# A change to a kernel

A Trainium2 kernel in Tile for eight cores. Each change is traced through the code before it is run; then its result is given, and at the end why.

## The inputs

From the reference program:

~~~python
D_MODEL = 2048
BATCH = 1
SEQ = 256
DEPTH = 1
SWA_Q_HEADS = 16
SWA_KV_HEADS = 2
SWA_HEAD_DIM = 64
SWA_WINDOW = 128
GDN_HEADS = 4
GDN_HEAD_DIM = 128
GDN_CONV = 4
GDN_CHUNK = 64
N_MEM = 256
XA_HEADS = 4
XA_HEAD_DIM = 128
D_FF = 4 * D_MODEL
N_BRANCH = 3
RMS_EPS = 1e-6
L2_EPS = 1e-6
SWA_Q_W = SWA_Q_HEADS * SWA_HEAD_DIM
SWA_KV_W = SWA_KV_HEADS * SWA_HEAD_DIM
GDN_W = GDN_HEADS * GDN_HEAD_DIM
XA_W = XA_HEADS * XA_HEAD_DIM
IN_SPLITS = (SWA_Q_W, SWA_KV_W, SWA_KV_W, 3 * GDN_W, GDN_HEADS, GDN_HEADS, GDN_W, XA_W, N_BRANCH * D_MODEL)
IN_WIDTH = sum(IN_SPLITS)
kernel_name = 'hybrid_swa_sink_gdn_memxattn_relu2_block'
_drawn_inputs = setup_float32
def setup_float32(seed: int = 0) -> dict:
    key = jax.random.key(0)
    ks = jax.random.split(key, 20)
    f32 = jnp.float32
    L, D = DEPTH, D_MODEL
    def nrm(k, shape, scale):
        return jax.random.normal(k, shape, f32) * scale
    x = nrm(ks[0], (BATCH, SEQ, D), 1.0)
    mem = nrm(ks[1], (BATCH, N_MEM, D), 1.0)
    g_mix = 1.0 + nrm(ks[2], (L, D), 0.02)
    w_in = nrm(ks[3], (L, D, IN_WIDTH), D ** -0.5)
    sinks = nrm(ks[4], (L, SWA_Q_HEADS), 0.5)
    conv_w = nrm(ks[5], (L, GDN_CONV, 3 * GDN_W), GDN_CONV ** -0.5)
    a_log = jnp.log(jax.random.uniform(ks[6], (L, GDN_HEADS), f32, 1.0, 16.0))
    dt = jnp.exp(jax.random.uniform(ks[7], (L, GDN_HEADS), f32, math.log(1e-3), math.log(1e-1)))
    dt_bias = dt + jnp.log(-jnp.expm1(-dt))
    gdn_norm_w = 1.0 + nrm(ks[8], (L, GDN_HEAD_DIM), 0.02)
    g_mem = 1.0 + nrm(ks[9], (L, D), 0.02)
    w_mem_kv = nrm(ks[10], (L, D, 2 * XA_W), D ** -0.5)
    w_swa_up = nrm(ks[11], (L, SWA_Q_W, D), SWA_Q_W ** -0.5)
    w_gdn_up = nrm(ks[12], (L, GDN_W, D), GDN_W ** -0.5)
    w_xa_up = nrm(ks[13], (L, XA_W, D), XA_W ** -0.5)
    w_out = nrm(ks[14], (L, D, D), D ** -0.5)
    g_mlp = 1.0 + nrm(ks[15], (L, D), 0.02)
    w_mlp_in = nrm(ks[16], (L, D, D_FF), D ** -0.5)
    w_mlp_out = nrm(ks[17], (L, D_FF, D), D_FF ** -0.5)
    g_final = 1.0 + nrm(ks[18], (D,), 0.02)
    return {'x': x, 'mem': mem, 'g_mix': g_mix, 'w_in': w_in, 'sinks': sinks, 'conv_w': conv_w,
            'a_log': a_log, 'dt_bias': dt_bias, 'gdn_norm_w': gdn_norm_w, 'g_mem': g_mem,
            'w_mem_kv': w_mem_kv, 'w_swa_up': w_swa_up, 'w_gdn_up': w_gdn_up, 'w_xa_up': w_xa_up,
            'w_out': w_out, 'g_mlp': g_mlp, 'w_mlp_in': w_mlp_in, 'w_mlp_out': w_mlp_out,
            'g_final': g_final}
def setup_float32(seed=0):
    import zlib
    import numpy as np
    out = dict(_drawn_inputs(seed))
    spreads = {}
    factors = {'g_mix': 4.746,
     'sinks': 200.0,
     'gdn_norm_w': 23.003,
     'g_mem': 36.314,
     'g_mlp': 13.191,
     'g_final': 22.861}
    for name, (base, spread) in spreads.items():
        noise = np.random.default_rng([zlib.crc32(name.encode()), seed]).standard_normal(out[name].shape)
        drawn = base * np.exp(spread * noise) if base else spread * noise
        out[name] = __import__('jax').numpy.asarray(drawn.astype(out[name].dtype))
    for name, factor in factors.items():
        out[name] = (out[name] * factor).astype(out[name].dtype)
    return out
def setup_inputs():
    return {k: jnp.asarray(v).astype(jnp.bfloat16) for k, v in setup_float32(0).items()}
~~~

## The kernel

This version passes the check below. Parts that the changes do not touch are left out, as marked.

~~~python
import numpy as np
import ml_dtypes
import concourse.bass as bass
from concourse import mybir
from concourse.kernels.custom_comms.mesh import tile_mesh_einops_device
BF = mybir.dt.bfloat16
F32 = mybir.dt.float32
F32R = mybir.dt.float32r
OP = mybir.AluOpType
AF = mybir.ActivationFunctionType
GROUPS = [list(range(8))]
EPS = 1e-6
# ... lines 13 to 16 left out
def _consts():
    i = np.arange(128)
    part, free = i[:, None], i[None, :]
    ident = (part == free)
    kj = np.arange(256)[None, :]
    band = (kj > part) & (kj <= part + 128)
    same8, same64 = (part // 8) == (free // 8), (part // 64) == (free // 64)
    low = part > free
# ... lines 25 to 31 stand in the diff
    V, S, T, G, Y = nc.vector, nc.scalar, nc.tensor, nc.gpsimd, nc.sync
    pid = nc.partition_id()
    j2, hh, g4, i4 = pid // 2, pid % 2, pid // 4, pid % 4
# ... lines 35 to 37 left out
    w_in = ins["w_in"][0].rearrange("(k p) n -> p k n", p=128)
# ... lines 39 to 41 left out
    DEP = mybir.DependencyInfo(mybir.DependencyClass.Sync, mybir.DependencyReason.DATA)
    es = ExitStack()
    with es:
        P0 = es.enter_context(tc.sbuf_pool(name="persist", bufs=1))
        PW = es.enter_context(tc.sbuf_pool(name="wide", bufs=NW))
        pt_cm = tc.sbuf_pool(name="temps", bufs=1)
        PT = pt_cm.__enter__()
        PS = es.enter_context(tc.psum_pool(name="psum", bufs=1))
        def ps_mm(shape, name):
            return PS.tile(shape, F32, name=name, tag="mm", bufs=4)
        def ps_g(shape, name, dt=F32):
            return PS.tile(shape, dt, name=name, tag="g", bufs=2)
        def ps_t(shape, name, dt=BF):
            return PS.tile(shape, dt, name=name, tag="t", bufs=2)
        def wide(name, dt=BF):
            n = 4096 if dt == BF else 2048
            return PW.tile([128, n], dt, name=name, tag="w8")
        def act(o, i, f, **kw):
            return S.activation(o, i, f, **kw)
        def stt(o, a, s, b, op0, op1, **kw):
            return V.scalar_tensor_tensor(o, a, s, b, op0, op1, **kw)
        def exchange(o, i, name, **kw):
            tile_mesh_einops_device(tc, o, i, replica_groups=GROUPS, stream=name, **kw)
        bulk_q = []
        def bulk(o, i):
            d = Y.dma_start(out=o, in_=i)
            if len(bulk_q) >= DEPTH:
                tc.add_manual_dep(d.ins, bulk_q[-DEPTH].ins.name, DEP, reason="bounded loads in flight")
            bulk_q.append(d)
            return d
        def pk(n, w=128):
            return pack[:, 128 * n:128 * n + w]
        ident = P0.tile([128, 128], BF, name="ident")
# ... lines 75 to 78 left out
        Y.dma_start(out=xt[0], in_=ins["x"][0, 0:128])
        S.dma_start(out=vrow[0:16], in_=ins["g_mix"][0].rearrange("(k p) -> k p", p=128))
        S.dma_start(out=ident[:], in_=ident_d[:, :])
        Y.dma_start(out=xt[1], in_=ins["x"][0, 128:256])
# ... lines 83 to 87 left out
        for m in range(3):
            G.dma_start(out=vrow2[4 * m:4 * m + 4], in_=ins["conv_w"][0, :, bass.ds(512 * m + j2 * 128, 128)])
        G.dma_start(out=vrow2[12:13], in_=ins["gdn_norm_w"][0:1])
        G.dma_start(out=vrow2[13:15], in_=ins["g_mlp"][0, bass.ds(pid * 256, 256)].rearrange("(k p) -> k p", p=128))
# ... lines 92 to 102 stand in the diff
        for h in range(2):
            bulk(mt[h], ins["mem"][0, 128 * h:128 * h + 128])
# ... lines 105 to 121 stand in the diff
        G.tensor_copy(onesr[:], onesf[:])
        identf = P0.tile([128, 128], F32, name="identf")
        G.tensor_copy(identf[:], ident[:])
        upf = P0.tile([128, 128], F32, name="upf")
# ... lines 126 to 133 left out
        hmask = P0.tile([128, 2], F32, name="hmask")
# ... lines 135 to 137 left out
        rs = P0.tile([128, 4], F32, name="rs")
        ssm = P0.tile([128, 4], F32, name="ssm")
        kvr = wide("kvr", F32)[:].rearrange("p (r f) -> p r f", r=8)
        junk, junk2 = [kvr.rearrange("p r f -> p (r f)")[:, 1024 * i:1024 * i + 1024].bitcast(BF) for i in range(2)]
        def rstd(o, i, n):
            act(o, i, AF.Ln, scale=1.0 / n, bias=epsc[:, 0:1])
            act(o, o, AF.Exp, scale=-0.5)
        rbc = P0.tile([128, 2, 256], F32, name="rbc")
# ... lines 146 to 153 stand in the diff
            for h in range(2):
                V.tensor_scalar(d[:, h], identf[:], scale[:, h:h + 1], None, OP.mult)
                T.matmul(p[:, h], onesr[:], d[:, h], start=True, stop=True)
            V.tensor_copy(rbc[:, which], p[:].rearrange("p h f -> p (h f)"))
        mt_t = {}
        wkvf = wide("wkvf", F32R)[:].rearrange("p (k n) -> p k n", k=16)
        wqcf = wide("wqcf", F32R)[:].rearrange("p (k n) -> p k n", k=16)
        mr = [wide(f"mr{q}", F32R)[:].rearrange("p (k n) -> p k n", k=8) for q in range(2)]
        ET = mybir.EngineType
        with tc.manual_schedule(engines={ET.PE, ET.DVE, ET.Activation}):
# ... lines 164 to 177 left out
                    p = PS.tile([128, 8, 128], BF, name=f"xtp{h}{q}", tag="mm", bufs=4)
# ... lines 179 to 192 left out
            last_dve = V.tensor_copy(gs[:, 4:8], gs[:, 0:4])
            vps2 = ps_t([128, 48], "vps2", BF)
            last_pe = T.transpose(vps2[:, 0:15], vrow2[0:15], ident[0:15, 0:15])
            V.tensor_copy(vec[:, 32:47], vps2[:, 0:15])
        dg = PT.tile([128, 12, 128], BF, name="dg")
        with tc.issue_after(last_dve.ins):
            for c in range(12):
# ... lines 200 to 205 stand in the diff
                for c in range(4):
                    G.tensor_tensor(wd[:, 4 * c:4 * c + 4], wsrc[:, 4 * c:4 * c + 4],
                                    gv[:, 4 * c:4 * c + 4].unsqueeze(2).broadcast_to([128, 4, 128]), OP.mult)
# ... lines 209 to 252 stand in the diff
        for h in range(2):
            for k in range(16):
                if h + k == 0:
                    with tc.issue_after(last_pe.ins):
# ... lines 257 to 268 left out
                p = PS.tile([128, 8, 128], BF, name=f"mtp{h}{q}", tag="mm", bufs=4)
# ... lines 270 to 288 left out
        act(sc[:, 7:8], sc[:, 7:8], AF.Ln, bias=1.0)
        act(sc[:, 8:9], sc[:, 7:8], AF.Exp, scale=-1.0)
        beta = sc[:, 8:9]
# ... lines 292 to 298 stand in the diff
        row = PT.tile([128, 257], F32, name="row")
        V.tensor_copy(row[:], pgc[:])
# ... lines 301 to 317 left out
        act(e1r[:], row[:, 0:128], AF.Exp)
        act(sc[:, 9:10], gc, AF.Exp)
# ... lines 320 to 325 stand in the diff
                T.matmul(cv[:, m], dg[:, 4 * m + t], qk4[:, m, t:t + 128], start=t == 0, stop=t == 3)
        th = PT.tile([128, 3, 128], F32, name="th")
        act(th[:], cv[:], AF.Exp, scale=-1.0)
        act(th[:], th[:], AF.Ln, bias=1.0)
        act(th[:], th[:], AF.Exp, scale=-1.0)
        s2 = PT.tile([128, 3, 128], F32, name="s2")
# ... lines 332 to 360 stand in the diff
        qkh = PT.tile([128, 2, 128], F32R, name="qkh")
        V.tensor_tensor(qkh[:], s2[:, 0:2], rn[:], OP.mult)
        qh, kh = qkh[:, 0], qkh[:, 1]
# ... lines 364 to 370 stand in the diff
        def f32(t):
            return t.bitcast(F32)
        def double(n, A, Q, nf):
            pq2 = ps_g([128, 3, 128], f"dq{n}")
            T.matmul(pq2[:, 2], A[:, 0], A[:, 1], start=True, stop=True)
            T.matmul(pq2[:, 0], A[:, 1], Q[:, 0], start=True, stop=True)
            T.matmul(pq2[:, 1], Q[:, 0], A[:, 1], start=True, stop=True)
            fill(nf)
            b4 = PT.tile([128, 128], F32R, name=f"b4{n}")
            S.copy(b4[:], pq2[:, 2])
            Q1 = PT.tile([128, 2, 128], F32R, name=f"q1{n}")
            V.tensor_tensor(Q1[:], f32(Q[:]), pq2[:, 0:2], OP.add)
            pq4 = ps_g([128, 2, 128], f"dr{n}")
            T.matmul(pq4[:, 0], b4[:], Q1[:, 0], start=True, stop=True)
            T.matmul(pq4[:, 1], Q1[:, 0], b4[:], start=True, stop=True)
            fill(nf)
            Q2 = PT.tile([128, 2, 128], F32R, name=f"q2{n}")
            V.tensor_tensor(Q2[:], f32(Q1[:]), pq4[:], OP.add)
            return Q2
# ... lines 390 to 396 stand in the diff
        S.copy(A2[:], ps1[:])
# ... lines 398 to 408 stand in the diff
        T.transpose(pkv[:, 0], s2[:, 2], identf[:])
        T.transpose(pkv[:, 1], f32(kh), identf[:])
# ... lines 411 to 416 left out
        stt(qd[:], f32(qh), DSC, e1r[:], OP.mult, OP.mult)
        ps5 = ps_g([128, 4, 128], "ps5")
        T.matmul(ps5[:, 2], AB[:, 1], AB[:, 0], start=True, stop=True)
# ... lines 420 to 442 stand in the diff
        act(zt[:], qk4[:, 3, 3:131], AF.Exp, scale=-1.0)
        act(zt[:], zt[:], AF.Ln, bias=1.0)
# ... lines 445 to 451 stand in the diff
        V.tensor_copy(ssend[:], psl[:])
        srecv = PT.tile([128, 8, 128], BF, name="srecv")
        exchange(srecv[:], ssend[:], "state", repeat="R p f -> S p R f")
        def out_start(po, n):
            osq = PT.tile([128, 128], F32R, name=f"osq{n}")
            act(osq[:], po[:], AF.Square)
            oz = PT.tile([128, 128], F32, name=f"oz{n}")
            V.tensor_tensor(oz[:], po[:], zs[:], OP.mult)
# ... lines 460 to 470 stand in the diff
        T.matmul(po0[:], uw[:, 0], qkt[:], start=True, stop=True)
        o0 = out_start(po0, 0)
        pqw = ps_g([128, 128], "pqw")
# ... lines 474 to 480 stand in the diff
        pvt = ps_t([128, 2, 128], "pvt")
# ... lines 482 to 540 stand in the diff
        V.tensor_scalar(xst[:, 1:2], xst[:, 0:1], -XS, None, OP.mult)
        xp = PT.tile([128, 256], F32, name="xp")
        act(xp[:], psx[:], AF.Exp, scale=XS, bias=xst[:, 1:2], accum_out=xst[:, 2:3])
# ... lines 544 to 582 stand in the diff
            T.matmul(pso[r, 0:128], vt[:, 0], spt[:, 3 * a], start=True, stop=True)
            T.matmul(pso[r, 128:256], vt[:, 0], spt[:, 3 * a + 1], start=True, stop=False)
            T.matmul(pso[r, 128:256], vt[:, 1], spt[:, 3 * a + 2], start=False, stop=True)
# ... lines 586 to 592 stand in the diff
            for m in range(2):
                T.transpose(p[:, m], xo[:, h, 128 * m:128 * m + 128], ident[:])
            S.copy(xres[:, h], p[:])
        wmi = [wide(f"wmi{c}")[:].rearrange("p (k n) -> p k n", k=16) for c in range(4)]
        def load_wmi(piece, after):
            c, e = piece // 2, piece % 2
# ... lines 599 to 613 stand in the diff
            pa = ps_mm([128, 2, 128], f"pua{h}")
            pc = ps_t([128, 2, 128], f"puc{h}", F32)
            pb = ps_g([128, 2, 128], f"pub{h}")
            for m in range(2):
                c = slice(128 * m, 128 * m + 128)
                for k in range(4):
                    mb = T.matmul(pb[:, m], wup[:, 8 + k, c], gb[h][:, 2 * k + h], start=k == 0, stop=k == 3)
# ... lines 621 to 634 left out
            V.tensor_tensor(ta[:], tg[:, h, 0], pa[:], OP.mult)
            V.tensor_tensor(ms[:], tb[:], ta[:], OP.add)
            t = PL.tile([128, 8, 2, 128], BF, name=f"gm{h}")
# ... lines 638 to 644 stand in the diff
            p = ps_mm([128, 2, 128], f"pwo{h}")
            for m in range(2):
                for r in range(16):
                    mo = T.matmul(p[:, m], wout[:, r, 128 * m:128 * m + 128], gm[h][:, r // 2, r % 2], start=r == 0, stop=r == 15)
# ... lines 649 to 735 stand in the diff
~~~

## The check

Each version is built for the chip and then run in the instruction-level simulator with its race detector on. The run must end, and the outputs must be finite and agree with the reference within bounds. A version can fail by a data race, a semaphore race, a deadlock, NaN or inf, wrong values, a read of memory that it has not written, or a refusal by the build. The simulator fills memory that was never written with NaN and refuses most reads of bytes that still belong to an earlier tile. Tile gives a tile its slot at its first write; tiles of one tag take their slots in the order in which the code first writes them, while other ready work may be reordered; a deadlock over slots is found when the kernel is built.

## Change 1, to the kernel above

~~~diff
--- before.py
+++ after.py
@@ -25,7 +25,8 @@
     dup = (free % 64) == part
     pack = np.concatenate([part <= free, low & same8, (free > part) & same8, low & same64 & ~same8,
                            low & ~same64, same8, dup], axis=1).astype(np.float32)
-    pack = np.concatenate([pack, np.where(band, 0.0, -1e30)], axis=1)
+    bandm = np.where(band, 0.0, -1e30)
+    pack = np.concatenate([pack, bandm[:, 128:256], bandm], axis=1)
     return ident.astype(ml_dtypes.bfloat16), pack.astype(ml_dtypes.bfloat16)
 def kernel(tc, ins, outs):
     nc = tc.nc
@@ -92,11 +93,13 @@
         adt = P0.tile([128, 2], BF, name="adt")
         G.dma_start(out=adt[:, 0:1], in_=ins["a_log"][0:1, bass.ds(j2, 1)].broadcast_to([128, 1]))
         G.dma_start(out=adt[:, 1:2], in_=ins["dt_bias"][0:1, bass.ds(j2, 1)].broadcast_to([128, 1]))
+        sinkb = P0.tile([128, 2], BF, name="sinkb")
+        G.dma_start(out=sinkb[:], in_=ins["sinks"][0:1, bass.ds(pid * 2, 2)].broadcast_to([128, 2]))
         gmem = P0.tile([128, 16], BF, name="gmem")
         G.dma_start(out=gmem[:], in_=ins["g_mem"][0].rearrange("(p k) -> p k", k=16))
         wab = P0.tile([128, 16, 8], BF, name="wab")
         Y.dma_start(out=wab[:], in_=w_in[:, :, 2816:2824])
-        pack = P0.tile([128, 7 * 128 + 256], BF, name="pack")
+        pack = P0.tile([128, 7 * 128 + 384], BF, name="pack")
         Y.dma_start(out=pack[:], in_=pack_d[:, :])
         mt_w = wide("mt")
         mt = [mt_w[:, 2048 * h:2048 * h + 2048] for h in range(2)]
@@ -105,17 +108,10 @@
         wx = wide("wx")[:].rearrange("p (a k n) -> p a k n", a=2, k=16)
         wkv8, wqc = wx[:, 0], wx[:, 1]
         bulk(wkv8, ins["w_mem_kv"][0].rearrange("(p k) n -> p k n", k=16))
-        bulk(wqc, w_in[:, :, bass.ds(3336 + j2 * 128, 128)])
         ws = wide("ws")[:].rearrange("p (a k n) -> p a k n", a=2, k=16)
         wsq, wskv = ws[:, 0], ws[:, 1]
-        bulk(wsq, w_in[:, :, bass.ds(pid * 128, 128)])
-        bulk(wskv[:, :, 0:64], w_in[:, :, bass.ds(1024 + g4 * 64, 64)])
-        bulk(wskv[:, :, 64:128], w_in[:, :, bass.ds(1152 + g4 * 64, 64)])
-        xo = P0.tile([128, 2, 256], BF, name="xo")
-        for h in range(2):
-            G.dma_start(out=xo[:, h], in_=ins["x"][0, 128 * h:128 * h + 128, bass.ds(pid * 256, 256)])
-        sinkb = P0.tile([128, 2], BF, name="sinkb")
-        G.dma_start(out=sinkb[:], in_=ins["sinks"][0:1, bass.ds(pid * 2, 2)].broadcast_to([128, 2]))
+        gs = PT.tile([128, 8, 132], BF, name="gs")
+        G.memset(gs[:], 0.0)
         onesf = P0.tile([128, 128], F32, name="onesf")
         G.memset(onesf[:], 1.0)
         onesr = P0.tile([128, 128], F32R, name="onesr")
@@ -146,8 +142,6 @@
         vec = P0.tile([128, 48], F32, name="vec")
         xg = wide("xg")[:].rearrange("p (k n) -> p k n", k=16)
         xr = [wide(f"xr{q}", F32R)[:].rearrange("p (k n) -> p k n", k=8) for q in range(2)]
-        gs = PT.tile([128, 8, 132], BF, name="gs")
-        G.memset(gs[:], 0.0)
         def rowbcast(which, scale):
             p = ps_t([128, 2, 128], f"prb{which}", F32)
             d = P0.tile([128, 2, 128], F32R, name=f"diag{which}")
@@ -200,6 +194,32 @@
                 V.tensor_scalar(dg[:, c], ident[:], vec[:, 32 + c:33 + c], None, OP.mult)
         gr = PT.tile([128, 8, 132], BF, name="gr")
         exchange(gr[:], gs[:], "a2a", rearrange="R p S f -> S p R f")
+        wgate = [wide(f"wgate{b}")[:].rearrange("p (k n) -> p k n", k=16) for b in range(3)]
+        def load_gate(b, after=None):
+            for c in range(2):
+                d = bulk(wgate[b][:, 8 * c:8 * c + 8], w_in[:, 8 * c:8 * c + 8, bass.ds(3848 + 2048 * b + pid * 256, 256)])
+                if after is not None and c == 1:
+                    tc.add_manual_dep(d.ins, after.ins.name, DEP, reason="behind the exchange")
+        load_gate(0, last_dve)
+        bulk(wqc, w_in[:, :, bass.ds(3336 + j2 * 128, 128)])
+        bulk(wsq, w_in[:, :, bass.ds(pid * 128, 128)])
+        bulk(wskv[:, :, 0:64], w_in[:, :, bass.ds(1024 + g4 * 64, 64)])
+        bulk(wskv[:, :, 64:128], w_in[:, :, bass.ds(1152 + g4 * 64, 64)])
+        load_gate(1)
+        load_gate(2)
+        xo = P0.tile([128, 2, 256], BF, name="xo")
+        for h in range(2):
+            G.dma_start(out=xo[:, h], in_=ins["x"][0, 128 * h:128 * h + 128, bass.ds(pid * 256, 256)])
+        wup = wide("wup")[:].rearrange("p (k n) -> p k n", k=16)
+        kv = lambda n: ins[n][0].rearrange("(k p) n -> p k n", p=128)
+        bulk(wup[:, 0:8], kv("w_swa_up")[:, :, bass.ds(pid * 256, 256)])
+        bulk(wup[:, 12:16], kv("w_xa_up")[:, :, bass.ds(pid * 256, 256)])
+        bulk(wup[:, 8:12], kv("w_gdn_up")[:, :, bass.ds(pid * 256, 256)])
+        wout = wide("wout")[:].rearrange("p (k n) -> p k n", k=16)
+        for c in range(2):
+            bulk(wout[:, 8 * c:8 * c + 8], kv("w_out")[:, 8 * c:8 * c + 8, bass.ds(pid * 256, 256)])
+        gf = P0.tile([128, 256], BF, name="gf")
+        Y.dma_start(out=gf[:], in_=ins["g_final"][bass.ds(pid * 256, 256)].unsqueeze(0).broadcast_to([128, 256]))
         pool_anchor = [x for x in nc.cur_bb.bb.instructions if x.engine == ET.Pool][-1]
         with tc.issue_after(pool_anchor):
             for wd, wsrc, gv in ((wkvf, wkv8, gmem), (wqcf, wqc, vec)):
@@ -209,44 +229,29 @@
         with tc.issue_after(last_dve.ins):
             adf = PT.tile([128, 2], F32, name="adf")
             V.tensor_copy(adf[:], adt[:])
-            sk4 = PT.tile([128, 2, 2], F32, name="sk4")
-            V.tensor_copy(sk4[:], sinkb[:].unsqueeze(1).broadcast_to([128, 2, 2]))
-            for c in range(2):
-                stt(junk2[:, 0:1024], mt[1][:, 1024 * c:1024 * c + 1024], 1.0, mt[1][:, 1024 * c:1024 * c + 1024], OP.mult, OP.mult,
-                    accum_out=ssm[:, 2 + c:3 + c])
         with tc.issue_after(last_act.ins):
-            for c in range(2):
-                act(junk[:, 0:1024], mt[0][:, 1024 * c:1024 * c + 1024], AF.Square, accum_out=ssm[:, c:c + 1])
+            for c in range(4):
+                act(junk[:, 0:1024], mt[c // 2][:, 1024 * (c % 2):1024 * (c % 2) + 1024], AF.Square, accum_out=ssm[:, c:c + 1])
         V.tensor_tensor(ss[:, 2:4], ssm[:, 0:4:2], ssm[:, 1:4:2], OP.add)
         rstd(rs[:, 2:4], ss[:, 2:4], 2048)
-        wgate = []
-        for b in range(3):
-            wt = wide(f"wgate{b}")[:].rearrange("p (k n) -> p k n", k=16)
-            for c in range(2):
-                bulk(wt[:, 8 * c:8 * c + 8], w_in[:, 8 * c:8 * c + 8, bass.ds(3848 + 2048 * b + pid * 256, 256)])
-            wgate.append(wt)
-        wup = wide("wup")[:].rearrange("p (k n) -> p k n", k=16)
-        kv = lambda n: ins[n][0].rearrange("(k p) n -> p k n", p=128)
-        bulk(wup[:, 0:8], kv("w_swa_up")[:, :, bass.ds(pid * 256, 256)])
-        bulk(wup[:, 12:16], kv("w_xa_up")[:, :, bass.ds(pid * 256, 256)])
-        bulk(wup[:, 8:12], kv("w_gdn_up")[:, :, bass.ds(pid * 256, 256)])
-        wout = wide("wout")[:].rearrange("p (k n) -> p k n", k=16)
-        for c in range(2):
-            bulk(wout[:, 8 * c:8 * c + 8], kv("w_out")[:, 8 * c:8 * c + 8, bass.ds(pid * 256, 256)])
         queue = deque()
-        def fill(n):
-            while n > 0 and queue:
-                queue.popleft()()
-                n -= 1
+        def fill(t):
+            while t > 0 and queue:
+                cost, go = queue.popleft()
+                go()
+                t -= cost
         def fill_all():
-            fill(len(queue))
-        def later(mms, done):
-            for n, (o, a, b, st, sp_) in enumerate(mms):
-                def go(o=o, a=a, b=b, st=st, sp_=sp_, last=n == len(mms) - 1):
-                    T.matmul(o, a, b, start=st, stop=sp_)
-                    if last:
-                        done()
-                queue.append(go)
+            fill(1e9)
+        def later(n, cost, alloc, mm, done):
+            box = []
+            def step(k):
+                if k == 0:
+                    box.append(alloc())
+                mm(box[0], k)
+                if k == n - 1:
+                    done(box[0])
+            for k in range(n):
+                queue.append((cost, lambda k=k: step(k)))
         order = tc.manual_schedule(engines={ET.PE})
         order.__enter__()
         pab = ps_t([128, 2, 8], "pab", F32)
@@ -292,7 +297,7 @@
         gB = PT.tile([128, 2, 128], F32R, name="gB")
         V.tensor_scalar(gB[:, 0], onesf[:], sc[:, 6:7], None, OP.mult)
         V.tensor_scalar(gB[:, 1], onesf[:], beta, None, OP.mult)
-        pgc = ps_mm([128, 257], "pgc")
+        pgc = ps_t([128, 257], "pgc", F32)
         T.matmul(pgc[:, 0:128], gB[:, 0], upr[:], start=True, stop=True)
         T.matmul(pgc[:, 128:256], gB[:, 1], identr[:], start=True, stop=True)
         T.matmul(pgc[:, 256:257], upf[:], sc[:, 6:7], start=True, stop=True)
@@ -320,6 +325,19 @@
         V.tensor_tensor(sc[:, 10:11], sc[:, 9:10], beta, OP.mult)
         V.tensor_scalar(sc[:, 12:13], gc, row[:, 127:128], None, OP.subtract)
         act(sc[:, 13:14], sc[:, 12:13], AF.Exp, scale=-1.0)
+        tg = P0.tile([128, 2, 3, 2, 128], BF, name="tg")
+        def gate(h, b):
+            tk = slice(128 * h, 128 * h + 128)
+            def done(p):
+                gt = P0.tile([128, 2, 128], F32, name=f"gt{h}{b}", tag="gt", bufs=2)
+                V.tensor_tensor(gt[:], p[:], rbc[:, 0, tk].unsqueeze(1).broadcast_to([128, 2, 128]), OP.mult)
+                V.tensor_scalar(gt[:], gt[:], -80.0, None, OP.max)
+                act(gt[:], gt[:], AF.Exp, scale=-1.0)
+                act(gt[:], gt[:], AF.Ln, bias=1.0)
+                act(tg[:, h, b], gt[:], AF.Exp, scale=-1.0)
+            later(32, 0.066, lambda: ps_mm([128, 2, 128], f"pgt{h}{b}"),
+                  lambda p, n: T.matmul(p[:, n // 16], wgate[b][:, n % 16, 128 * (n // 16):128 * (n // 16) + 128], xg[:, n % 16, tk],
+                                        start=n % 16 == 0, stop=n % 16 == 15), done)
         cv = ps_g([128, 3, 128], "cv")
         for m in range(3):
             for t in range(4):
@@ -332,29 +350,32 @@
         V.tensor_tensor(s2[:], th[:], cv[:], OP.mult)
         sq = PT.tile([128, 2, 128], F32R, name="sq")
         act(sq[:], s2[:, 0:2], AF.Square)
-        rowbcast(1, rs[:, 2:4])
-        pmk = ps_mm([128, 256], "pmk")
         kvs = PT.tile([128, 256], F32, name="kvs")
         qc = PT.tile([128, 128], F32, name="qc")
-        def kv_done():
-            V.tensor_tensor(kvs[:], pmk[:], rbc[:, 1], OP.mult)
-            exchange(kvr, kvs[:], "kv", repeat="R p f -> S p R f")
-        later([(pmk[:], wkvf[:, k], mr[k // 8][:, k % 8], k == 0, k == 15) for k in range(16)], kv_done)
-        pqc = ps_mm([128, 128], "pqc")
-        def qc_done():
-            V.tensor_tensor(qc[:], pqc[:], rbc[:, 0, bass.ds(hh * 128, 128)], OP.mult)
-        later([(pqc[:], wqcf[:, k], xr[k // 8][:, k % 8, bass.ds(hh * 128, 128)], k == 0, k == 15) for k in range(16)], qc_done)
         qT = PT.tile([128, 256], BF, name="qT")
         kvT = PT.tile([128, 256], BF, name="kvT")
-        pq = ps_mm([128, 256], "pq")
-        pkvs = ps_mm([128, 256], "pkvs")
-        later([(pq[:], wsq[:, k], xg[:, k], k == 0, k == 15) for k in range(16)],
-              lambda: V.tensor_tensor(qT[:], pq[:], rbc[:, 0], OP.mult))
-        later([(pkvs[:], wskv[:, k], xg[:, k], k == 0, k == 15) for k in range(16)],
-              lambda: V.tensor_tensor(kvT[:], pkvs[:], rbc[:, 0], OP.mult))
+        def kv_done(p):
+            rowbcast(1, rs[:, 2:4])
+            V.tensor_tensor(kvs[:], p[:], rbc[:, 1], OP.mult)
+            exchange(kvr, kvs[:], "kv", repeat="R p f -> S p R f")
+        later(16, 0.131, lambda: ps_mm([128, 256], "pmk"),
+              lambda p, k: T.matmul(p[:], wkvf[:, k], mr[k // 8][:, k % 8], start=k == 0, stop=k == 15), kv_done)
+        gate(0, 0)
+        gate(1, 0)
+        later(16, 0.066, lambda: ps_mm([128, 128], "pqc"),
+              lambda p, k: T.matmul(p[:], wqcf[:, k], xr[k // 8][:, k % 8, bass.ds(hh * 128, 128)], start=k == 0, stop=k == 15),
+              lambda p: V.tensor_tensor(qc[:], p[:], rbc[:, 0, bass.ds(hh * 128, 128)], OP.mult))
+        later(16, 0.131, lambda: ps_mm([128, 256], "pq"),
+              lambda p, k: T.matmul(p[:], wsq[:, k], xg[:, k], start=k == 0, stop=k == 15),
+              lambda p: V.tensor_tensor(qT[:], p[:], rbc[:, 0], OP.mult))
+        later(16, 0.131, lambda: ps_mm([128, 256], "pkvs"),
+              lambda p, k: T.matmul(p[:], wskv[:, k], xg[:, k], start=k == 0, stop=k == 15),
+              lambda p: V.tensor_tensor(kvT[:], p[:], rbc[:, 0], OP.mult))
+        gate(0, 1)
+        fill(1.6)
         pss = ps_g([128, 2, 128], "pss")
         T.matmul(pss[:], onesr[:], sq[:], start=True, stop=True)
-        fill(6)
+        fill(0.9)
         rn = PT.tile([128, 2, 128], F32, name="rn")
         act(rn[:], pss[:], AF.Ln, bias=epsc[:, 0:1])
         act(rn[:], rn[:], AF.Exp, scale=-0.5)
@@ -364,7 +385,7 @@
         DSC = 128.0 ** -0.5
         pkk = ps_g([128, 2, 128], "pkk")
         T.matmul(pkk[:], kh, qkh[:], start=True, stop=True)
-        fill(4)
+        fill(0.5)
         L4 = PT.tile([128, 4, 128], F32R, name="L4")
         kk = pkk[:, 1].unsqueeze(1).broadcast_to([128, 2, 128])
         V.tensor_tensor(L4[:, 0:2], kk, D4[:, 0:2], OP.mult)
@@ -390,7 +411,7 @@
         ps1 = ps_g([128, 2, 128], "ps1")
         T.matmul(ps1[:, 0], L4[:, 1], L4[:, 0], start=True, stop=True)
         T.matmul(ps1[:, 1], L4[:, 0], L4[:, 1], start=True, stop=True)
-        fill(4)
+        fill(0.55)
         Q0 = PT.tile([128, 2, 128], F32R, name="Q0")
         V.tensor_tensor(Q0[:], identf[:].unsqueeze(1).broadcast_to([128, 2, 128]), f32(L4[:, 0:2]), OP.subtract)
         A2 = PT.tile([128, 2, 128], F32R, name="A2")
@@ -398,11 +419,11 @@
         V.tensor_tensor(L4[:, 2:4], kk, D4[:, 2:4], OP.mult)
         qkt = PT.tile([128, 128], F32R, name="qkt")
         stt(qkt[:], pkk[:, 0], DSC, dTm[:], OP.mult, OP.mult)
-        X8 = double(0, A2, Q0, 5)
+        X8 = double(0, A2, Q0, 0.55)
         ps4 = ps_g([128, 2, 128], "ps4")
         T.matmul(ps4[:, 0], X8[:, 1], L4[:, 2], start=True, stop=True)
         ps4_mm = T.matmul(ps4[:, 1], L4[:, 2], X8[:, 1], start=True, stop=True)
-        fill(4)
+        fill(0.55)
         AB = PT.tile([128, 2, 128], F32R, name="AB")
         S.copy(AB[:], ps4[:])
         pkv = ps_t([128, 2, 128], "pkv", F32)
@@ -420,23 +441,23 @@
         T.matmul(ps5[:, 3], AB[:, 0], AB[:, 1], start=True, stop=True)
         T.matmul(ps5[:, 0], AB[:, 1], X8[:, 0], start=True, stop=True)
         T.matmul(ps5[:, 1], X8[:, 0], AB[:, 1], start=True, stop=True)
-        fill(5)
+        fill(0.55)
         A2b = PT.tile([128, 2, 128], F32R, name="A2b")
         S.copy(A2b[:], ps5[:, 2:4])
         Q0b = PT.tile([128, 2, 128], F32R, name="Q0b")
         V.tensor_tensor(Q0b[:], f32(X8[:]), ps5[:, 0:2], OP.subtract)
-        X = double(1, A2b, Q0b, 5)
+        X = double(1, A2b, Q0b, 0.55)
         ps8 = ps_g([128, 3, 128], "ps8")
         T.matmul(ps8[:, 0], L4[:, 3], X[:, 1], start=True, stop=True)
         T.matmul(ps8[:, 1:3], X[:, 1], uwr[:], start=True, stop=True)
-        fill(6)
+        fill(0.55)
         PTt = PT.tile([128, 128], F32R, name="PTt")
         S.copy(PTt[:], ps8[:, 0])
         w0 = PT.tile([128, 2, 128], F32R, name="w0")
         V.tensor_copy(w0[:], ps8[:, 1:3])
         ps9 = ps_g([128, 2, 128], "ps9")
         T.matmul(ps9[:], PTt[:], w0[:], start=True, stop=True)
-        fill(6)
+        fill(0.55)
         uw = PT.tile([128, 2, 128], F32R, name="uw")
         V.tensor_tensor(uw[:], f32(w0[:]), ps9[:], OP.subtract)
         zt = PT.tile([128, 128], F32, name="zt")
@@ -445,7 +466,6 @@
         act(zt[:], zt[:], AF.Exp, scale=-1.0)
         zs = PT.tile([128, 128], F32, name="zs")
         stt(zs[:], qk4[:, 3, 3:131], vec[:, 44:45], zt[:], OP.mult, OP.mult)
-        fill_all()
         psl = ps_g([128, 128], "psl")
         T.matmul(psl[:], kdec[:], uw[:, 0], start=True, stop=True)
         ssend = PT.tile([128, 128], BF, name="ssend")
@@ -460,11 +480,12 @@
             return osq, oz
         def out_end(osq, oz, n):
             pos = ps_g([128, 128], f"pos{n}")
-            T.matmul(pos[:], onesr[:], osq[:], start=True, stop=True)
+            pm = T.matmul(pos[:], onesr[:], osq[:], start=True, stop=True)
             orr = PT.tile([128, 128], F32, name=f"orr{n}")
             rstd(orr[:], pos[:], 128)
             V.tensor_tensor(sb[n][:], oz[:], orr[:], OP.mult)
             exchange(gb[n][:], sb[n][:], f"gdn{n}", repeat="R p f -> S p R f")
+            return pm
         gb = [P0.tile([128, 8, 128], BF, name=f"gb{h}") for h in range(2)]
         sb = [PT.tile([128, 128], BF, name=f"sb{h}") for h in range(2)]
         po0 = ps_g([128, 128], "po0")
@@ -474,7 +495,28 @@
         T.matmul(pqw[:], uw[:, 1], qkt[:], start=True, stop=True)
         zz = PT.tile([128, 128], F32R, name="zz")
         V.tensor_tensor(zz[:], qd[:], pqw[:], OP.subtract)
-        pkd = ps_mm([128, 256], "pkd")
+        fill(0.55)
+        out_end(*o0, 0)
+        fill(0.066 * 40)
+        sin = PT.tile([128, 128], F32R, name="sin")
+        with tc.high_priority():
+            sin_op = V.tensor_scalar(sin[:], srecv[:].rearrange("p r f -> p (r f)")[:, bass.ds(j2 * 256, 128)], hmask[:, 1:2], None, OP.mult)
+        po = ps_g([128, 128], "po")
+        T.matmul(po[:], uw[:, 0], qkt[:], start=True, stop=False)
+        T.matmul(po[:], sin[:], zz[:], start=False, stop=True)
+        o1 = out_start(po, 1)
+        fill(0.55)
+        pos1_mm = out_end(*o1, 1)
+        fill_all()
+        for b, h in ((2, 0), (1, 1), (2, 1)):
+            gate(h, b)
+        kvrf = kvr.rearrange("p r f -> p (r f)")
+        mk = PT.tile([128, 256], F32, name="mk")
+        mvT = PT.tile([128, 256], F32, name="mvT")
+        with tc.issue_after(sin_op.ins):
+            V.tensor_copy(mk[:], kvrf[:, bass.ds(j2 * 256, 256)])
+            V.tensor_copy(mvT[:], kvrf[:, bass.ds(j2 * 256 + 1024, 256)])
+        pkd = ps_t([128, 256], "pkd", F32)
         T.matmul(pkd[:], pack[0:64, 6 * 128:7 * 128], kvT[0:64], start=True, stop=True)
         kd = PT.tile([128, 256], BF, name="kd")
         S.copy(kd[:], pkd[:])
@@ -482,59 +524,24 @@
         for t in range(2):
             T.transpose(pvt[:, t], kvT[:, 128 * t:128 * t + 128], ident[:])
         vt = PT.tile([128, 2, 64], BF, name="vt")
-        S.copy(vt[:], pvt[:, :, 64:128])
-        out_end(*o0, 0)
-        tg = P0.tile([128, 2, 3, 2, 128], BF, name="tg")
-        def gate(h, b):
-            tk = slice(128 * h, 128 * h + 128)
-            p = ps_mm([128, 2, 128], f"pgt{h}{b}")
-            def done():
-                gt = P0.tile([128, 2, 128], F32, name=f"gt{h}{b}", tag="gt", bufs=2)
-                V.tensor_tensor(gt[:], p[:], rbc[:, 0, tk].unsqueeze(1).broadcast_to([128, 2, 128]), OP.mult)
-                V.tensor_scalar(gt[:], gt[:], -80.0, None, OP.max)
-                act(gt[:], gt[:], AF.Exp, scale=-1.0)
-                act(gt[:], gt[:], AF.Ln, bias=1.0)
-                act(tg[:, h, b], gt[:], AF.Exp, scale=-1.0)
-            later([(p[:, m], wgate[b][:, k, 128 * m:128 * m + 128], xg[:, k, tk], k == 0, k == 15)
-                   for m in range(2) for k in range(16)], done)
-        mask = pack[:, 7 * 128:7 * 128 + 256]
-        sm = PT.tile([128, 2, 384], F32, name="sm")
+        V.tensor_copy(vt[:], pvt[:, :, 64:128])
+        psx = ps_g([128, 256], "psx")
+        T.matmul(psx[:], qc[:], mk[:], start=True, stop=True)
+        pmv = ps_g([128, 2, 128], "pmv")
+        for t in range(2):
+            T.transpose(pmv[:, t], mvT[:, 128 * t:128 * t + 128], identf[:])
+        mv = PT.tile([128, 2, 128], BF, name="mv")
+        S.copy(mv[:], pmv[:])
+        mask = pack[:, 7 * 128:7 * 128 + 384]
+        pw = []
         for a in range(2):
             r = slice(64 * a, 64 * a + 64)
-            pw = ps_t([128, 384], f"pw{a}", F32)
-            T.matmul(pw[:, 128:384], qT[r, 128:256], kd[r, :], start=True, stop=True)
-            T.matmul(pw[:, 0:128], qT[r, 0:128], kd[r, 0:128], start=True, stop=True)
-            stt(sm[:, a, 128:384], pw[:, 128:384], 0.125, mask, OP.mult, OP.add)
-            stt(sm[:, a, 0:128], pw[:, 0:128], 0.125, mask[:, 128:256], OP.mult, OP.add)
-        wst = PT.tile([128, 6, 4], F32, name="wst")
-        V.tensor_reduce(wst[:, 0, 0:2], sm[:, :, 0:128], mybir.AxisListType.X, OP.max)
-        V.tensor_reduce(wst[:, 0, 2:4], sm[:, :, 128:384], mybir.AxisListType.X, OP.max)
-        skf = sk4[:].rearrange("p a b -> p (a b)")
-        V.tensor_tensor(wst[:, 1], wst[:, 0], skf, OP.max)
-        V.tensor_scalar(wst[:, 2], wst[:, 1], -1.0, None, OP.mult)
-        V.tensor_tensor(wst[:, 3], skf, wst[:, 1], OP.subtract)
-        act(wst[:, 3], wst[:, 3], AF.Exp)
-        sp = sm
-        for n in range(2):
-            c = slice(0, 128) if n == 0 else slice(128, 384)
-            for a in range(2):
-                i = 2 * n + a
-                act(sp[:, a, c], sm[:, a, c], AF.Exp, bias=wst[:, 2, i:i + 1], accum_out=wst[:, 4, i:i + 1])
-        V.tensor_tensor(wst[:, 5], wst[:, 3], wst[:, 4], OP.add)
-        V.reciprocal(wst[:, 5], wst[:, 5])
-        spn = PT.tile([128, 2, 384], BF, name="spn")
-        for n in range(2):
-            c = slice(0, 128) if n == 0 else slice(128, 384)
-            for a in range(2):
-                i = 2 * n + a
-                V.tensor_scalar(spn[:, a, c], sp[:, a, c], wst[:, 5, i:i + 1], None, OP.mult)
-        kvrf = kvr.rearrange("p r f -> p (r f)")
-        mk = PT.tile([128, 256], F32, name="mk")
-        V.tensor_copy(mk[:], kvrf[:, bass.ds(j2 * 256, 256)])
-        mvT = PT.tile([128, 256], F32, name="mvT")
-        V.tensor_copy(mvT[:], kvrf[:, bass.ds(j2 * 256 + 1024, 256)])
-        psx = ps_mm([128, 256], "psx")
-        T.matmul(psx[:], qc[:], mk[:], start=True, stop=True)
+            p = ps_t([128, 384], f"pw{a}", F32)
+            T.matmul(p[:], ident[:], mask, start=True, stop=False)
+            T.matmul(p[:, 128:384], qT[r, 128:256], kd[r, :], start=False, stop=False)
+            T.matmul(p[:, 0:128], qT[r, 0:128], kd[r, 0:128], start=False, stop=True)
+            pw.append(p)
+        fill(0.6)
         XS = 128.0 ** -0.5
         xst = PT.tile([128, 4], F32, name="xst")
         V.tensor_reduce(xst[:, 0:1], psx[:], mybir.AxisListType.X, OP.max)
@@ -544,39 +551,54 @@
         V.reciprocal(xst[:, 3:4], xst[:, 2:3])
         xpn = PT.tile([128, 256], BF, name="xpn")
         V.tensor_scalar(xpn[:], xp[:], xst[:, 3:4], None, OP.mult)
-        pmv = ps_t([128, 2, 128], "pmv", F32)
+        wst = PT.tile([128, 6, 4], F32, name="wst")
+        for a in range(2):
+            V.tensor_reduce(wst[:, 0, a:a + 1], pw[a][:, 0:128], mybir.AxisListType.X, OP.max)
+            V.tensor_reduce(wst[:, 0, 2 + a:3 + a], pw[a][:, 128:384], mybir.AxisListType.X, OP.max)
+        sk4 = PT.tile([128, 2, 2], F32, name="sk4")
+        V.tensor_copy(sk4[:], sinkb[:].unsqueeze(1).broadcast_to([128, 2, 2]))
+        skf = sk4[:].rearrange("p a b -> p (a b)")
+        stt(wst[:, 1], wst[:, 0], 0.125, skf, OP.mult, OP.max)
+        V.tensor_scalar(wst[:, 2], wst[:, 1], -1.0, None, OP.mult)
+        V.tensor_tensor(wst[:, 3], skf, wst[:, 1], OP.subtract)
+        sp = PT.tile([128, 2, 384], F32, name="sp")
+        spn = PT.tile([128, 2, 384], BF, name="spn")
+        cs = (slice(0, 128), slice(128, 384))
+        for n in range(2):
+            for a in range(2):
+                i = 2 * n + a
+                act(sp[:, a, cs[n]], pw[a][:, cs[n]], AF.Exp, scale=0.125, bias=wst[:, 2, i:i + 1], accum_out=wst[:, 4, i:i + 1])
+        act(wst[:, 3], wst[:, 3], AF.Exp)
+        V.tensor_tensor(wst[:, 5], wst[:, 3], wst[:, 4], OP.add)
+        V.reciprocal(wst[:, 5], wst[:, 5])
+        for n in range(2):
+            for a in range(2):
+                i = 2 * n + a
+                if a:
+                    act(spn[:, a, cs[n]], sp[:, a, cs[n]], AF.Copy, scale=wst[:, 5, i:i + 1])
+                else:
+                    V.tensor_scalar(spn[:, a, cs[n]], sp[:, a, cs[n]], wst[:, 5, i:i + 1], None, OP.mult)
+        fill(0.066 * 32)
+        pxt = ps_g([128, 2, 128], "pxt", BF)
         for t in range(2):
-            T.transpose(pmv[:, t], mvT[:, 128 * t:128 * t + 128], identf[:])
-        mv = PT.tile([128, 2, 128], BF, name="mv")
-        S.copy(mv[:], pmv[:])
-        for b in range(3):
-            gate(0, b)
-        fill(40)
-        sin = PT.tile([128, 128], F32R, name="sin")
-        sin_op = V.tensor_scalar(sin[:], srecv[:].rearrange("p r f -> p (r f)")[:, bass.ds(j2 * 256, 128)], hmask[:, 1:2], None, OP.mult)
-        po = ps_g([128, 128], "po")
-        T.matmul(po[:], uw[:, 0], qkt[:], start=True, stop=False)
-        T.matmul(po[:], sin[:], zz[:], start=False, stop=True)
-        o1 = out_start(po, 1)
-        fill(12)
-        out_end(*o1, 1)
+            T.transpose(pxt[:, t], xpn[:, 128 * t:128 * t + 128], ident[:])
+        xpt = PT.tile([128, 2, 128], BF, name="xpt")
+        V.tensor_copy(xpt[:], pxt[:])
+        fill(0.6)
+        sa = PT.tile([128, 384], BF, name="sa")
+        pxo = ps_g([128, 128], "pxo")
+        for t in range(2):
+            T.matmul(pxo[:], mv[:, t], xpt[:, t], start=t == 0, stop=t == 1)
+        S.copy(sa[:, 256:384], pxo[:])
+        fill(0.7)
         pst = ps_t([128, 6, 128], "pst")
         for a in range(2):
             for t in range(3):
                 T.transpose(pst[:, 3 * a + t], spn[:, a, 128 * t:128 * t + 128], ident[:])
         spt = PT.tile([128, 6, 128], BF, name="spt")
-        S.copy(spt[:], pst[:])
-        pxt = ps_t([128, 2, 128], "pxt")
-        for t in range(2):
-            T.transpose(pxt[:, t], xpn[:, 128 * t:128 * t + 128], ident[:])
-        xpt = PT.tile([128, 2, 128], BF, name="xpt")
-        V.tensor_copy(xpt[:], pxt[:])
-        fill(10)
-        sa = PT.tile([128, 384], BF, name="sa")
-        pxo = ps_t([128, 128], "pxo", F32)
-        for t in range(2):
-            T.matmul(pxo[:], mv[:, t], xpt[:, t], start=t == 0, stop=t == 1)
-        S.copy(sa[:, 256:384], pxo[:])
+        S.copy(spt[:, 0:3], pst[:, 0:3])
+        V.tensor_copy(spt[:, 3:6], pst[:, 3:6])
+        fill(0.55)
         pso = ps_t([128, 256], "pso", F32)
         for a in range(2):
             r = slice(64 * a, 64 * a + 64)
@@ -586,7 +608,7 @@
         V.tensor_copy(sa[:, 0:256], pso[:])
         ga = wide("ga")[:, 0:3072].rearrange("p (r f) -> p r f", r=8)
         exchange(ga, sa[:], "attn", repeat="R p f -> S p R f")
-        fill_all()
+        fill(2.4)
         xres = P0.tile([128, 2, 2, 128], F32, name="xres")
         for h in range(2):
             p = ps_t([128, 2, 128], f"pxr{h}")
@@ -599,15 +621,11 @@
             d = bulk(wmi[c][:, 8 * e:8 * e + 8], kv("w_mlp_in")[:, 8 * e:8 * e + 8, bass.ds(pid * 1024 + 256 * c, 256)])
             tc.add_manual_dep(d.ins, after.ins.name, DEP, reason="between exchanges")
         load_wmi(0, sin_op)
-        wmo = []
-        for c in range(4):
-            wmo.append(wide(f"wmo{c}")[:].rearrange("p (k n) -> p k n", k=8))
-        wmo_d = ins["w_mlp_out"][0, bass.ds(pid * 1024, 1024)].rearrange("(k p) n -> p k n", p=128)
-        gm, hT, g3, rsend, hres = [], [], [], [], []
+        load_wmi(1, pos1_mm)
+        wmo = [wide(f"wmo{c}")[:].rearrange("p (k n) -> p k n", k=16) for c in range(4)]
+        gm, hT, g3, hqs = [], [], [], []
         pt_cm.__exit__(None, None, None)
         PL = es.enter_context(tc.sbuf_pool(name="late", bufs=1, reuse_waits="tile"))
-        for b in range(3):
-            gate(1, b)
         def up(h):
             tk = slice(128 * h, 128 * h + 128)
             ms = PL.tile([128, 2, 128], BF, name=f"ms{h}")
@@ -638,7 +656,8 @@
             exchange(t[:].rearrange("p r m f -> p r (m f)"), ms[:].rearrange("p m f -> p (m f)"), f"mrg{h}",
                      repeat="R p f -> S p R f")
             gm.append(t)
-            load_wmi(1 + h, mb)
+            if h == 0:
+                load_wmi(2, mb)
         def proj(h):
             ht = PL.tile([128, 2, 128], F32, name=f"hT{h}")
             hs = PL.tile([128, 2, 128], BF, name=f"hs{h}")
@@ -649,87 +668,86 @@
             if h == 0:
                 load_wmi(3, mo)
             V.tensor_tensor(ht[:], p[:], xres[:, h], OP.add)
-            V.tensor_tensor(hs[:], ht[:], vec[:, 45:47].unsqueeze(2).broadcast_to([128, 2, 128]), OP.mult)
+            V.tensor_tensor(hs[:, 0:2], ht[:], vec[:, 45:47].unsqueeze(2).broadcast_to([128, 2, 128]), OP.mult)
+            hq = PL.tile([128, 2, 128], F32R, name=f"hq{h}")
+            act(hq[:], ht[:], AF.Square)
             t = PL.tile([128, 8, 2, 128], BF, name=f"g3{h}")
             exchange(t[:].rearrange("p r m f -> p r (m f)"), hs[:].rearrange("p m f -> p (m f)"), f"h{h}",
                      repeat="R p f -> S p R f")
+            hqs.append(hq)
             g3.append(t)
             hT.append(ht)
-        fill(48)
         up(0)
         fill_all()
         up(1)
         proj(0)
         proj(1)
         order.__exit__(None, None, None)
-        rT = [wide(f"rT{h}")[:, 0:1024].rearrange("p (k n) -> p k n", k=8) for h in range(2)]
-        for c in range(4):
-            for h in range(2):
+        rg = [wide(f"rg{q}")[:].rearrange("p (r m t) -> p r m t", r=8, m=4) for q in range(4)]
+        for h in range(2):
+            for c in range(4):
                 p = ps_mm([128, 2, 128], f"pmi{h}{c}")
                 for e in range(2):
                     for k in range(16):
                         mi = T.matmul(p[:, e], wmi[c][:, k, 128 * e:128 * e + 128], g3[h][:, k // 2, k % 2],
                                       start=k == 0, stop=k == 15)
-                        if c + h + e + k == 0:
+                        if h + c + e + k == 0:
                             for piece in range(4, 8):
                                 load_wmi(piece, mi)
                             for cc in range(4):
                                 for f in range(2):
-                                    bulk(wmo[cc][:, 4 * f:4 * f + 4], wmo_d[:, 4 * f:4 * f + 4, 512 * cc:512 * cc + 512])
+                                    bulk(wmo[cc][:, 8 * f:8 * f + 8],
+                                         kv("w_mlp_out")[:, 16 * cc + 8 * f:16 * cc + 8 * f + 8, bass.ds(pid * 256, 256)])
                 rl = PL.tile([128, 2, 128], F32, name=f"rl{h}{c}", tag="rl", bufs=2)
                 act(rl[:], p[:], AF.Relu)
-                V.tensor_tensor(rT[h][:, 2 * c:2 * c + 2], rl[:], p[:], OP.mult)
-        gf = PL.tile([128, 256], BF, name="gf")
-        for t in range(16):
-            Y.dma_start(out=gf[8 * t:8 * t + 8], in_=ins["g_final"].rearrange("(c f) -> c f", f=256))
+                if c % 2 == 0:
+                    rt = PL.tile([128, 4, 128], BF, name=f"rt{h}{c}")
+                V.tensor_tensor(rt[:, 2 * (c % 2):2 * (c % 2) + 2], rl[:], p[:], OP.mult)
+                if c % 2:
+                    q = 2 * h + c // 2
+                    exchange(rg[q].rearrange("p r m t -> p r (m t)"), rt[:].rearrange("p m t -> p (m t)"), f"act{q}",
+                             repeat="R p f -> S p R f")
+        hrow, hsum = [], []
+        hst = PL.tile([128, 2, 2], F32, name="hst")
         for h in range(2):
-            p = ps_t([128, 256], f"pht{h}", F32)
+            p = ps_t([128, 260], f"pht{h}", F32)
             for m in range(2):
                 T.transpose(p[:, 128 * m:128 * m + 128], hT[h][:, m], identf[:])
-            t = PL.tile([128, 256], BF, name=f"rsend{h}")
-            S.copy(t[:], p[:])
-            u = PL.tile([128, 256], BF, name=f"hres{h}")
-            exchange(u[:].rearrange_multi_partition("(t r) f -> t r f", r=8), t[:], f"res{h}",
-                     rearrange="R (S t) f -> S t R f", strict_dest=False, sizes={"t": 16})
-            hres.append(u)
-        prs = []
-        blk = PL.tile([128, 128], F32, name="blk")
-        G.tensor_copy(blk[:], pk(5))
+            for m in range(2):
+                T.matmul(p[:, 256:258], hqs[h][:, m], onesr[:, 0:2], start=m == 0, stop=m == 1)
+            t = PL.tile([128, 256], F32, name=f"hrow{h}")
+            S.copy(t[:], p[:, 0:256])
+            V.tensor_copy(hst[:, h], p[:, 256:258])
+            hrow.append(t)
+        hsg = PL.tile([128, 8, 4], F32, name="hsg")
+        exchange(hsg[:], hst[:].rearrange("p h c -> p (h c)"), "hsum", repeat="R p f -> S p R f")
+        hss = PL.tile([128, 4], F32, name="hss")
+        V.tensor_reduce(hss[:], hsg[:].rearrange("p r c -> p c r"), mybir.AxisListType.X, OP.add)
+        V.tensor_scalar(hss[:], hss[:], 1.0 / 2048, EPS, OP.mult, OP.add)
+        V.reciprocal(hss[:], hss[:])
         for h in range(2):
-            pp = wide(f"part{h}")[:, 0:2048]
-            for c in range(4):
-                p = ps_mm([128, 512], f"pmo{h}{c}")
-                for k in range(8):
-                    T.matmul(p[:], rT[h][:, k], wmo[c][:, k], start=k == 0, stop=k == 7)
-                if c % 2:
-                    V.tensor_copy(pp[:, 512 * c:512 * c + 512], p[:])
-                else:
-                    S.copy(pp[:, 512 * c:512 * c + 512], p[:])
-            pr = PL.tile([128, 8, 256], BF, name=f"prec{h}")
-            prs.append(pr)
-            exchange(pr[:].rearrange_multi_partition("(t c) r f -> t c r f", c=8),
-                     pp.rearrange("p (c f) -> p c f", c=8), f"part{h}",
-                     rearrange="R (S t) c f -> S t c R f", strict_dest=False, sizes={"t": 16})
-        for h in range(2):
-            pr = prs[h]
-            fs = PL.tile([128, 8], F32, name=f"fs{h}")
+            po_ = ps_mm([128, 256], f"pmo{h}")
+            n = 0
+            for q in range(2):
+                for r in range(8):
+                    for m in range(4):
+                        kk_ = 8 * r + 4 * q + m
+                        T.matmul(po_[:], rg[2 * h + q][:, r, m], wmo[kk_ // 16][:, kk_ % 16], start=n == 0, stop=n == 63)
+                        n += 1
+            x2 = PL.tile([128, 256], F32, name=f"x2{h}")
+            stt(x2[:], po_[:], hss[:, 2 * h:2 * h + 1], hrow[h][:], OP.mult, OP.add)
+            fo = PL.tile([128, 258], BF, name=f"fo{h}")
             fj = PL.tile([128, 256], F32, name=f"fj{h}")
-            act(fj[:], hres[h][:], AF.Square, accum_out=fs[:, 0:1])
-            pf = ps_g([128, 1], f"pf{h}")
-            T.matmul(pf[:], blk[:], fs[:, 0:1], start=True, stop=True)
-            V.tensor_scalar(fs[:, 1:2], pf[:], 1.0 / 2048, EPS, OP.mult, OP.add)
-            V.reciprocal(fs[:, 2:3], fs[:, 1:2])
-            psum = ps_mm([128, 256], f"pfin{h}")
-            for r in range(8):
-                T.matmul(psum[:], ident[:], pr[:, r], start=r == 0, stop=r == 7)
-            x2 = PL.tile([128, 256], F32, name=f"x2{h}")
-            stt(x2[:], psum[:], fs[:, 2:3], hres[h][:], OP.mult, OP.add)
-            act(fj[:], x2[:], AF.Square, accum_out=fs[:, 3:4])
-            pf2 = ps_g([128, 1], f"pf2{h}")
-            T.matmul(pf2[:], blk[:], fs[:, 3:4], start=True, stop=True)
-            rstd(fs[:, 4:5], pf2[:], 2048)
-            fo = PL.tile([128, 256], BF, name=f"fo{h}")
-            stt(fo[:], x2[:], fs[:, 4:5], gf[:], OP.mult, OP.mult)
-            fr = wide(f"fr{h}")[:, 0:2048].rearrange("p (r f) -> p r f", r=8)
-            exchange(fr, fo[:], f"fin{h}", repeat="R p f -> S p R f")
-            Y.dma_start(out=out[128 * h:128 * h + 128].rearrange("(r t) (c f) -> (t c) r f", r=8, c=8), in_=fr)
+            fs = PL.tile([128, 3], F32, name=f"fs{h}")
+            act(fj[:], x2[:], AF.Square, accum_out=fs[:, 2:3])
+            V.tensor_tensor(fo[:, 0:256], x2[:], gf[:], OP.mult)
+            V.tensor_copy(fo[:, 256:257], fs[:, 2:3])
+            V.tensor_tensor(fo[:, 257:258], fs[:, 2:3], fo[:, 256:257], OP.subtract)
+            frb = PL.tile([128, 8, 258], BF, name=f"fr{h}")
+            exchange(frb[:], fo[:], f"fin{h}", repeat="R p f -> S p R f")
+            V.tensor_reduce(fs[:, 0:1], frb[:, :, 256:258], mybir.AxisListType.XY, OP.add)
+            rstd(fs[:, 1:2], fs[:, 0:1], 2048)
+            ot = PL.tile([128, 8, 256], BF, name=f"ot{h}")
+            V.tensor_scalar(ot[:, 0:5], frb[:, 0:5, 0:256], fs[:, 1:2], None, OP.mult)
+            act(ot[:, 5:8], frb[:, 5:8, 0:256], AF.Copy, scale=fs[:, 1:2])
+            Y.dma_start(out=out[128 * h:128 * h + 128].rearrange("t (r f) -> t r f", r=8), in_=ot[:])
~~~

### Trace

1. Hunks in order.
- Constants: the mask in `pack` becomes 384 wide, `pack` becomes 7*128+384.
- `sinkb` moves up. The `wqc`, `wsq`, `wskv` and `xo` loads move down. `gs` is made earlier.
- After the a2a exchange, `wgate`, `wup`, `wout` (tag w8) and `gf` are loaded.
- The `mt` squares all go to ACT. `fill` and `later` become cost-driven with late allocation. `pgc` goes to tag t.
- `rowbcast(1)` moves into `kv_done`. Gates are queued early.
- The attention mask goes in by a matmul. `psx`, `pmv`, `pxt`, `pxo` go to tag g.
- The MLP runs h outermost, exchanges activations into `rg0..3`, and uses column slices of `w_mlp_out`. New `hsum` exchange and new final norm.

2. Mask: does each column keep its old value? Before, columns 128:384 took the 256-wide band and 0:128 took `mask[:,128:256]`. Now `[bandm[:, 128:256], bandm]` puts exactly those in place. Width 896+384 = 1280 equals the tile. `T.matmul(p[:], ident[:], mask, start=True...)` has zeros times -1e30, which stay finite. Scores then add: start clears the bank's bits and writes all 384 columns, so the bits are set, and the two start=False matmuls accumulate, as the Trainium skill's PSUM page describes. The scale 0.125 is applied afterwards; -1.25e29 plus bias gives exp 0.

3. Row tiles: for a=1 the score matmuls use rows 64:128 while the mask matmul uses rows 0:128 in the same bank. That page warns about different row tiles in one bank at one time. The mask matmul occupies every row group, so the next one shares row groups with it rather than sitting beside it, and both score matmuls of one `a` use the same rows. The two values of `a` have separate tiles `pw0` and `pw1`. No concurrent pair is left.

4. Softmax: `wst[:,0]` columns are a and 2+a, that is 2n+a; `skf` has the same order. `stt(wst[:, 1], wst[:, 0], 0.125, skf, OP.mult, OP.max)` gives the scaled maximum. The exponent uses scale 0.125 and bias -max, so every exponent is at most 0, and the sink term too. `sk4` reads `sinkb`, loaded near the start. `act(..., AF.Copy, scale=wst[...])` uses a per-partition scale; the ScalarE page says a scale may be a pointer operand. Whether Copy has a further builder rule is not stated.

5. w8 slots. Does early loading of gates starve `wkvf`? NW is not printed. In the old order the live set when `mr1` is written: mt, ws, kvr, xg, xr0, xr1, wkvf, wqcf, three wgate, wup, wout, mr0, mr1 = 15 (wx free once `wqcf` is made). In the new order: mt, wx, kvr, xg, xr0, xr1, wgate0, ws, wgate1, wgate2, wup, wout, wkvf, wqcf = 14, then wx frees and mr0, mr1 make 15. The need is the same, so the slot count that served before serves here.

6. Late w8 tiles: with h outermost, all four `wmi` live until h=1. wmi 4 + wmo 4 + rg 4 = 12, which is below 15. `wmo` is written before `rg0`, and by then the gates have finished their readers, and wup, ga and wout theirs in `up` and `proj`. No cycle.

7. Y queue: `load_gate(0, last_dve)` holds later loads behind a DVE copy. That copy depends on the x path and its loads, issued earlier (`xt`, `wg`, `vrow`, `ident`). It needs none of the held loads. `load_wmi(1, pos1_mm)` waits on a PE instruction earlier in PE order than any use of `wmi`. `load_wmi(2, mb)` and `(3, mo)` likewise. These close.

8. `fill` by hand: the queue begins with 16 kv steps at 0.131. `fill(1.6)` runs 13; `fill(0.9)` runs the last 3, so `kv_done` runs `rowbcast(1, ...)` after `pss`. Its t-tile comes after `pab` and `pgc`, both read by engines that need no later PE work. It then writes `rbc[:,1]` before `kvs` reads it. The remaining items, including pqc, pq, pkvs and gates (0,0), (1,0), (0,1), drain at `fill_all()` before `kvT`, `qc` and `qT` are read.

9. Last three gates: the pairs give gate(0,2), gate(1,1), gate(1,2), so with the earlier three all six exist. 96 steps at 0.066: fills run 10, 32, 10, 11, 9, 37 = 109, so all are written before `up(0)` and before `pt_cm` exits.

10. PSUM tags. g: `pkk` stays until `qkt`, with `ps1` beside it; `dq0` waits for a DVE/ACT read that needs no later PE work. Later `psx` and `pmv`: `pxt` waits for the `pmv` copy or the `xp` act. t: `pw0` and `pw1` stay until the exponentials; `pst` is the next t-tile and follows `spn` anyway. The largest is 1536 bytes, within a bank. mm tiles are allocated one after another with `done` freeing each. Nothing circular.

11. Kv path: `mk` and `mvT` read `kvr` after its exchange was issued in `kv_done`; `issue_after(sin_op.ins)` only delays them on DVE. `junk` is written earlier in kvr by ACT, and Tile tracks the overlap.

12. MLP indices: `rt` slot 2*(c%2)+e holds local feature 256c+128e+p. After exchange, `rg[2h+q][:, r, m]` is feature 1024r+512q+128m+p. `kk_ = 8*r+4*q+m` gives the same times 128. First r=0,q=0,m=0: 0; middle r=3,q=1,m=2: 30, in wmo[1] index 14; last: 63, wmo[3] index 15. Loads at 16cc+8f match. The count runs to n=63, stop set there.

13. `hsum`: `hq[:,m]` as stationary with `onesr[:,0:2]` gives the token sum of squares in two equal columns, 256:258 of a 260-wide tile (1040 bytes). Its start clears only bits, not the transposed data beside it. Summing 8 ranks, `hss[:, 2*h]` is 1/(mean+eps), which is the squared rstd that relu squared needs. `hrow` holds the same tokens and columns as `po_`.

14. Final: the sum of squares travels as bf16 high plus remainder in columns 256 and 257; the reduction over [8,2] goes to F32. `ot[:,0:5]` and `[5:8]` cover all eight ranks, and the output view is "t (r f)". Rounding `fo` before the scale adds one bf16 rounding, small against any bound.

15. Space: late tiles add `ot` (8192 B), `fr` (8256 B), `rt`, `hrow`, `hq`, and lose `prec`, `hres`, `rsend`, `blk`. The growth is about 15 KiB in the pool that replaces PT. NW and several P0 and PT tiles are left out, so the total cannot be formed.

16. Weighing: no trace reached a fault. The riskiest new access is the start=False score matmuls onto the mask, closed by the full-width start=True mask matmul just before them. Residual doubt lies in SBUF space and builder rules for the Copy scale. The version is expected to pass.

Verdict before the run: it passes the check (chance of passing: 73 in 100).

### Result

The version passed the check.

## Why change 1 passed

A near version produced NaN or inf:

~~~text
concourse.bass_interp.WorkerFailure: Worker process crashed during simulation: 1 (exit code 1), 4 (exit code 1), 5 (exit code 1), 6 (exit code 1), 7 (exit code 1), 8 (exit code 1)
Worker 1 raised bass_rust.NonfiniteError: hst_1635 has 2 nan elements, 0.1953125%
(The other workers' errors are in this exception's `raised`, and on stderr.)
~~~

From that version to this one:

~~~diff
--- before.py
+++ after.py
@@ -720,8 +720,8 @@
             V.tensor_copy(hst[:, h], p[:, 256:258])
             hrow.append(t)
-        hsg = PL.tile([128, 8, 8], BF, name="hsg")
-        exchange(hsg[:], hst[:].bitcast(BF).rearrange("p h c -> p (h c)"), "hsum", repeat="R p f -> S p R f")
+        hsg = PL.tile([128, 8, 4], F32, name="hsg")
+        exchange(hsg[:], hst[:].rearrange("p h c -> p (h c)"), "hsum", repeat="R p f -> S p R f")
         hss = PL.tile([128, 4], F32, name="hss")
-        V.tensor_reduce(hss[:], hsg[:].bitcast(F32).rearrange("p r c -> p c r"), mybir.AxisListType.X, OP.add)
+        V.tensor_reduce(hss[:], hsg[:].rearrange("p r c -> p c r"), mybir.AxisListType.X, OP.add)
         V.tensor_scalar(hss[:], hss[:], 1.0 / 2048, EPS, OP.mult, OP.add)
         V.reciprocal(hss[:], hss[:])
@@ -737,15 +737,14 @@
             x2 = PL.tile([128, 256], F32, name=f"x2{h}")
             stt(x2[:], po_[:], hss[:, 2 * h:2 * h + 1], hrow[h][:], OP.mult, OP.add)
-            fo = PL.tile([128, 130], F32, name=f"fo{h}")
-            fob = fo[:].bitcast(BF)
+            fo = PL.tile([128, 258], BF, name=f"fo{h}")
             fj = PL.tile([128, 256], F32, name=f"fj{h}")
-            act(fj[:], x2[:], AF.Square, accum_out=fo[:, 128:129])
-            V.memset(fo[:, 129:130], 0.0)
-            V.tensor_tensor(fob[:, 0:256], x2[:], gf[:], OP.mult)
-            fr = PL.tile([128, 8, 130], F32, name=f"fr{h}")
-            frb = fr[:].bitcast(BF)
-            exchange(frb, fob, f"fin{h}", repeat="R p f -> S p R f")
-            fs = PL.tile([128, 2], F32, name=f"fs{h}")
-            V.tensor_reduce(fs[:, 0:1], fr[:, :, 128], mybir.AxisListType.X, OP.add)
+            fs = PL.tile([128, 3], F32, name=f"fs{h}")
+            act(fj[:], x2[:], AF.Square, accum_out=fs[:, 2:3])
+            V.tensor_tensor(fo[:, 0:256], x2[:], gf[:], OP.mult)
+            V.tensor_copy(fo[:, 256:257], fs[:, 2:3])
+            V.tensor_tensor(fo[:, 257:258], fs[:, 2:3], fo[:, 256:257], OP.subtract)
+            frb = PL.tile([128, 8, 258], BF, name=f"fr{h}")
+            exchange(frb[:], fo[:], f"fin{h}", repeat="R p f -> S p R f")
+            V.tensor_reduce(fs[:, 0:1], frb[:, :, 256:258], mybir.AxisListType.XY, OP.add)
             rstd(fs[:, 1:2], fs[:, 0:1], 2048)
             ot = PL.tile([128, 8, 256], BF, name=f"ot{h}")
~~~

The message names `hst`, the source of the new statistics exchange, and the passing version computes `hst` by the same lines and changes how it is sent. `hst` is F32 and is sent as F32: `exchange(hsg[:], hst[:].rearrange("p h c -> p (h c)"), "hsum", ...)`, into `hsg = PL.tile([128, 8, 4], F32, ...)`.

The near version sent `hst[:].bitcast(BF)`. Each F32 becomes two BF16 elements, the lower made of low mantissa bits. If those hold an all-ones exponent field and a nonzero fraction, the element reads as NaN although the F32 is finite. The message fits: 2 elements at 0.1953125% means 1024 elements, which is 128 × 8 BF16, the bitcast view; the F32 view has 512. Two is likely one sum, since `onesr[:, 0:2]` makes two equal columns.

The rule is read from the message's element count: the simulator checks a tensor for finiteness in the dtype it is accessed as.

The final exchange had the same exposure through `fob = fo[:].bitcast(BF)`; no message names it. It now carries a true BF16 value plus a remainder: `V.tensor_tensor(fo[:, 257:258], fs[:, 2:3], fo[:, 256:257], OP.subtract)`.

A same-dtype copy followed by bitcasting back would preserve the F32 bits; not run on a chip.

The trace in hindsight. Steps 2, 12 and 13 decided it: mask, feature indices and statistics trace correctly. Step 13 followed the sums but never asked in which dtype the exchange reads `hst`, the point where the near version failed; step 14 only noted the high-plus-remainder form.

Step 15 is off: "about 15 KiB" recounts, unpadded, to 24768 bytes added less 11264 lost (`gf` moves out too), 13504 bytes or 13.2 KiB. Step 10's "largest is 1536 bytes" holds for the `pw` and `pst` tiles; `ps5` in tag g is 2048, still one bank.

Step 8 is wrong about where the remaining items drain: recounting the fills, gates (0,0) and (1,0), pqc, pq, pkvs and 14 steps of gate(0,1) are issued before `fill_all()`, which runs only the last 18 steps of gate(0,1). Its conclusion, that `kvT`, `qc` and `qT` are written before they are read, holds.

Steps 5, 6 and 15 rested on left-out `NW` and tiles. The pass settles space, slots and the build's acceptance of the Copy scale.

To carry over. When an exchange is added or its payload dtype changed, check that the tile is sent in the dtype it was computed in: F32 sent through a BF16 bitcast can show NaN to the simulator's finiteness check.
